# A change to a kernel

A Trainium2 kernel in Tile. Each change is traced through the code before it is run; then its result is given, and at the end why.

## The inputs

From the reference program:

~~~python
D_MODEL = 2048
BATCH = 1
SEQ = 256
DEPTH = 1
MEM_LEN = 256
D_MIX = 2 * D_MODEL
GM_WIDTH = D_MODEL // 2 * 2 // 2 * 2 // 2
GM_WIDTH = D_MIX // 2
GM_GROUPS = 4
GM_CHUNK = 128
SSM_WIDTH = D_MIX - GM_WIDTH
SSM_HEADDIM = 64
SSM_HEADS = SSM_WIDTH // SSM_HEADDIM
SSM_GROUPS = 8
SSM_STATE = 128
SSM_CONV = 4
SSM_CHUNK = 128
SSM_CONV_CH = SSM_WIDTH + 2 * SSM_GROUPS * SSM_STATE
IN_COLS = 2 * GM_WIDTH + SSM_WIDTH + SSM_CONV_CH + SSM_HEADS
XA_HEADS = 4
XA_HEADDIM = D_MODEL // XA_HEADS
D_FF = 5632
EPS = 1e-6
kernel_name = "hybrid_gmlp_ssd_macaron_memxattn"
_drawn_inputs = setup_inputs
def setup_inputs(seed: int = 0) -> dict:
    key = jax.random.key(seed)
    ks = jax.random.split(key, 32)
    f32 = jnp.float32
    def nrm(k, shape, scale):
        return jax.random.normal(k, shape, f32) * scale
    def gain(k, shape):
        return 1.0 + 0.1 * jax.random.normal(k, shape, f32)
    L = DEPTH
    dt0 = jnp.exp(jax.random.uniform(ks[12], (L, SSM_HEADS), f32) * (np.log(0.1) - np.log(0.001)) + np.log(0.001))
    dt_bias = dt0 + jnp.log(-jnp.expm1(-dt0))
    return {
        "x": nrm(ks[0], (BATCH, SEQ, D_MODEL), 1.0),
        "mem": nrm(ks[1], (BATCH, MEM_LEN, D_MODEL), 1.0),
        "ffn1_norm": gain(ks[2], (L, D_MODEL)),
        "ffn1_w_gu": nrm(ks[3], (L, D_MODEL, 2 * D_FF), D_MODEL ** -0.5),
        "ffn1_w_down": nrm(ks[4], (L, D_FF, D_MODEL), D_FF ** -0.5),
        "mix_norm": gain(ks[5], (L, D_MODEL)),
        "w_in": nrm(ks[6], (L, D_MODEL, IN_COLS), D_MODEL ** -0.5),
        "gm_v_norm": gain(ks[7], (L, GM_WIDTH)),
        "gm_w_s": nrm(ks[8], (L, GM_GROUPS, GM_CHUNK, GM_CHUNK), GM_CHUNK ** -0.5),
        "gm_b_s": gain(ks[9], (L, GM_GROUPS, GM_CHUNK)),
        "ssm_conv_w": nrm(ks[10], (L, SSM_CONV, SSM_CONV_CH), SSM_CONV ** -0.5),
        "ssm_conv_b": nrm(ks[11], (L, SSM_CONV_CH), 0.02),
        "ssm_dt_bias": dt_bias,
        "ssm_a_log": jnp.log(jax.random.uniform(ks[13], (L, SSM_HEADS), f32, 1.0, 16.0)),
        "ssm_d": gain(ks[14], (L, SSM_HEADS)),
        "ssm_norm": gain(ks[15], (L, SSM_WIDTH)),
        "w_out": nrm(ks[16], (L, D_MIX, D_MODEL), D_MIX ** -0.5),
        "xa_norm": gain(ks[17], (L, D_MODEL)),
        "mem_norm": gain(ks[18], (L, D_MODEL)),
        "xa_w_q": nrm(ks[19], (L, D_MODEL, D_MODEL), D_MODEL ** -0.5),
        "xa_w_kv": nrm(ks[20], (L, D_MODEL, 2 * D_MODEL), D_MODEL ** -0.5),
        "xa_w_o": nrm(ks[21], (L, D_MODEL, D_MODEL), D_MODEL ** -0.5),
        "ffn2_norm": gain(ks[22], (L, D_MODEL)),
        "ffn2_w_gu": nrm(ks[23], (L, D_MODEL, 2 * D_FF), D_MODEL ** -0.5),
        "ffn2_w_down": nrm(ks[24], (L, D_FF, D_MODEL), D_FF ** -0.5),
        "final_norm": gain(ks[25], (D_MODEL,)),
    }
def setup_inputs(seed=0):
    import zlib
    import numpy as np
    out = dict(_drawn_inputs(seed))
    spreads = {}
    factors = {'ssm_conv_b': 3.972, 'xa_norm': 7.312, 'mem_norm': 5.096, 'ffn2_norm': 6.719}
    for name, (base, spread) in spreads.items():
        noise = np.random.default_rng([zlib.crc32(name.encode()), seed]).standard_normal(out[name].shape)
        drawn = base * np.exp(spread * noise) if base else spread * noise
        out[name] = __import__('jax').numpy.asarray(drawn.astype(out[name].dtype))
    for name, factor in factors.items():
        out[name] = (out[name] * factor).astype(out[name].dtype)
    return out
~~~

## The kernel

This version passes the check below. Parts that the changes do not touch are left out, as marked.

~~~python
from contextlib import ExitStack
import concourse.bass as bass
import concourse.tile as tile
from concourse import mybir
from concourse.masks import make_identity
from concourse._compat import with_exitstack
F32 = mybir.dt.float32
F32R = mybir.dt.float32r
AF = mybir.ActivationFunctionType
ALU = mybir.AluOpType
AX = mybir.AxisListType
PSUM = bass.MemoryType.PSUM
DRAM = bass.MemoryType.DRAM
P = 128
D = 2048
S = 256
NT = S // P
DFF = 5632
GM = 2048
SSM = 2048
HEADS = 32
HD = 64
GROUPS = 8
REP = HEADS // GROUPS
CONV = 4
XH = 4
XD = D // XH
EPS = 1e-6
BIG = 3.0e38
NC = 512
KG = 4
KP = 2
LOG1P_TERMS = 9
C_FFN1, C_MIX, C_SSM, C_XA, C_MEM, C_FFN2 = (16 * i for i in range(6))
C_CW = 96
C_CB = C_CW + 128
C_GB = C_CB + 32
N_COLS = C_GB + 4
@with_exitstack
def hybrid_layer(ctx: ExitStack, tc: tile.TileContext, x, mem, w_gu1, w_dn1, w_in, w_s, w_out,
                 w_q, w_kv, w_o, w_gu2, w_dn2, cols, rows, gm_vn, fin, out):
    nc = tc.nc
    const = ctx.enter_context(tc.tile_pool(name="const", bufs=1))
    wraw = ctx.enter_context(tc.tile_pool(name="wraw", bufs=3))
    whigh = ctx.enter_context(tc.tile_pool(name="whigh", bufs=3))
    wlow = ctx.enter_context(tc.tile_pool(name="wlow", bufs=2))
    wsum = ctx.enter_context(tc.tile_pool(name="wsum", bufs=1))
    wshigh = ctx.enter_context(tc.tile_pool(name="wshigh", bufs=1))
    wslow = ctx.enter_context(tc.tile_pool(name="wslow", bufs=1))
    big = ctx.enter_context(tc.tile_pool(name="big", bufs=12))
    tmp = ctx.enter_context(tc.tile_pool(name="tmp", bufs=6))
    small = ctx.enter_context(tc.tile_pool(name="small", bufs=2))
    mm = ctx.enter_context(tc.tile_pool(name="mm", bufs=8, space=PSUM))
    dram = ctx.enter_context(tc.tile_pool(name="dram", bufs=1, space=DRAM))
    steps, put_off = [0], []
    def pe(ins):
        return tc.keep_in_program_order(ins)
    def matmul(out, lhsT, rhs, start=False, stop=False):
        return pe(nc.tensor.matmul(out, lhsT=lhsT, rhs=rhs, start=start, stop=stop))
    def transpose(out, in_, identity):
        return pe(nc.tensor.transpose(out=out, in_=in_, identity=identity))
    def later(fn, by=1):
        put_off.append((steps[0] + by, len(put_off), fn))
    def step(shut=False, of=1):
        steps[0] += of
        for job in sorted(put_off, key=lambda j: j[:2]):
            if job[0] <= steps[0] and not shut:
                put_off.remove(job)
                job[2]()
    def slot(shape, dtype, name):
        return big.tile(shape, dtype, name=name, tag="slot")
    def half_k(dtype, name):
        return tmp.tile([P, NC], dtype, name=name, tag="t2k")
    def side(name):
        return mm.tile([P, NC], F32, name=name, tag="bank")
    h = [const.tile([P, NT, NC], F32, name=f"h{n}") for n in range(4)]
    x_v = x.rearrange("(t p) d -> p t d", p=P)
    def x_load(i, queue=nc.sync):
        c = i * KP * P
        queue.dma_start(out=h[c // NC][:, :, c % NC:c % NC + KP * P], in_=x_v[:, :, c:c + KP * P])
    x_load(0, nc.scalar)
    col = const.tile([P, N_COLS], F32, name="col")
    nc.scalar.dma_start(out=col, in_=cols)
    x_load(2, nc.scalar)
    warm = const.tile([P, 1], F32, name="warm")
    nc.vector.memset(warm, 0.0)
    nc.scalar.activation(warm, warm, AF.Silu)
    rowb = const.tile([P, 3, HEADS], F32, name="rowb")
    nc.gpsimd.dma_start(out=rowb, in_=rows.rearrange("(o r) h -> o r h", o=1).broadcast_to([P, 3, HEADS]))
    ident = const.tile([P, P], F32, name="ident")
    make_identity(nc, ident)
    ones = const.tile([P, P], F32, name="ones")
    nc.gpsimd.memset(ones, 1.0)
    neghalf = const.tile([P, NT], F32, name="neghalf")
    nc.gpsimd.memset(neghalf, -0.5)
    pair = const.tile([2 * HEADS, HEADS], F32, name="pair")
    nc.gpsimd.tensor_tensor(out=pair, in0=ident[:2 * HEADS, :HEADS], in1=ident[:2 * HEADS, HEADS:2 * HEADS], op=ALU.add)
    PLAIN = {(0, 0): 0, (0, 1): 1, (1, 0): 2, (1, 1): 3}
    FOR_SUMS = {(0, 0): 0, (1, 0): 1, (1, 1): 2, (0, 1): 3}
    def load(w, r0, cs, at, fine=False):
        raw = wraw.tile([P, 2 * KP, NC], F32, name="raw")
# ... lines 102 to 118 left out
        return raw
    def behind(instructions):
        order = ExitStack()
        for ins in instructions:
            order.enter_context(tc.issue_after(ins))
        return order
    def high(pool, x, n):
        t = pool.tile([P, 2 * KP, NC], F32R, name="hi")
        nc.scalar.copy(out=t[:, :n], in_=x[:, :n])
        return t
    last_split = []
    def split_op(**kw):
        with behind(last_split):
            last_split[:] = [nc.vector.tensor_tensor(**kw).ins]
    def low(pool, x, hi, n):
        t = pool.tile([P, 2 * KP, NC], F32R, name="lo")
        split_op(out=t[:, :n], in0=x[:, :n], in1=hi[:, :n].bitcast(F32), op=ALU.subtract)
        return t
    def split(raw, fine=False):
        if not fine:
            hi = high(whigh, raw, 2 * KP)
            return hi, low(wlow, raw, hi, 2 * KP)
        hi = whigh.tile([P, 2 * KP, NC], F32R, name="hi")
        lo = wlow.tile([P, 2 * KP, NC], F32R, name="lo")
        for b in range(2 * KP):
            nc.scalar.copy(out=hi[:, b], in_=raw[:, b])
            split_op(out=lo[:, b], in0=raw[:, b], in1=hi[:, b].bitcast(F32), op=ALU.subtract)
        return hi, lo
    def split_sums(raw):
        t = wsum.tile([P, 4, NC], F32, name="sum")
        split_op(out=t[:, 0:2], in0=raw[:, 0:3:2], in1=raw[:, 3:4].broadcast_to([P, 2, NC]), op=ALU.add)
        split_op(out=t[:, 2], in0=t[:, 0], in1=raw[:, 2], op=ALU.add)
        split_op(out=t[:, 3], in0=t[:, 2], in1=raw[:, 1], op=ALU.add)
        hi = high(whigh, raw, 3)
        lo = low(wlow, raw, hi, 3)
        thi = high(wshigh, t, 4)
        tlo = low(wslow, t, thi, 4)
        return [(hi[:, i], lo[:, i]) for i in range(3)] + [(thi[:, i], tlo[:, i]) for i in range(4)]
    ready = {}
    def proj_tok(w, r0, xts, cs, evac, kts=D // P):
        n = kts // KP
        ps = {}
        for i in range(n):
            hi, lo = split(load(w, r0 + i * KP * P, cs, PLAIN))
            order = [(t, k) for k in range(KP) for t in range(NT)]
            if i in (0, n - 1):
                order.sort()
            for t, k in order:
                if t not in ps:
                    ps[t] = [side("acc") for _ in range(2)]
                kt = i * KP + k
                xh, xl = tokens(xts[i], k, t)
                first, last = kt == 0, kt == n * KP - 1
                for j in range(2):
                    matmul(ps[t][j], xh, hi[:, 2 * k + j], start=first)
                    matmul(ps[t][j], xh, lo[:, 2 * k + j])
                for j in range(2):
                    matmul(ps[t][j], xl, hi[:, 2 * k + j], stop=last)
                if last:
                    evac(t, ps[t])
            step()
    SOWN = {"m2": (2, 1), "m3": (7, 2), "m4": (3, 6)}
    SHARED = {"m1": (0, 0), "m6": (6, 5), "m5": (5, 3), "m7": (4, 4)}
    HOME = {(0, 0): "m2", (0, 1): "m3", (1, 0): "m4", (1, 1): "c11"}
    def tokens(x, k, t=None):
        f, n = (0, NT) if t is None else (t, 1)
        if len(x.shape) == 4:
            return tuple(x[:, i, 2 * k + f:2 * k + f + n].rearrange("p f s -> p (f s)") for i in range(2))
        return tuple(x[:, k, i * S + f * P:i * S + (f + n) * P] for i in range(2))
    def proj_sum(w, r0, xps, kinds, cs, mid, evac, order=None, fine=0):
        n = len(kinds)
        order = list(range(n)) if order is None else order
        s_at = [m for m, i in enumerate(order) if kinds[i] == "S"]
        c_at = [m for m, i in enumerate(order) if kinds[i] == "C"]
        banks = {}
        def product(name, pairs, stop):
            start = name not in banks
            if start:
                banks[name] = side("acc")
            seq = [x for ah, al, bh, bl in pairs for x in ((ah, bh), (ah, bl), (al, bh))]
            for m, (a, b) in enumerate(seq):
                matmul(banks[name], a, b, start=start and m == 0, stop=stop and m == len(seq) - 1)
        for m, i in enumerate(order):
            end = m == n - 1
            key = (id(w), r0, i, cs)
# ... lines 204 to 217 left out
            else:
                x = xps[i]
                with behind(xps.made[i] if m < fine else ()):
                    hi, lo = split(raw, m < fine)
                turns = [((t, j), range(KP)) for t, j in HOME]
                if m < fine:
                    turns = [((t, j), (k,)) for k in range(KP) for j in range(2) for t in range(NT)]
                for a, ((t, j), ks) in enumerate(turns):
                    name = HOME[t, j]
                    product(name, [(*tokens(x, k, t), hi[:, 2 * k + j], lo[:, 2 * k + j]) for k in ks],
                            m == (c_at[-1] if name == "c11" else n - 1))
                    if end and ks[-1] == KP - 1:
                        evac(t, j, banks[name])
                    if a == len(turns) // 2 - 1:
                        step(shut=s_at[0] <= m < s_at[-1], of=0.5)
                step(shut=s_at[0] - 1 < m < s_at[-1], of=0.5)
                continue
            step(shut=s_at[0] - 1 < m < s_at[-1])
    def proj_feat(w, xts, n0):
        ps = [side("acc").rearrange("p (c s) -> p c s", c=2) for _ in range(2)]
        for i in range(D // P // (2 * KP)):
            raw = wraw.tile([P, 2 * KP, NC], F32, name="raw")
            nc.sync.dma_start(out=raw, in_=w[2 * i * KP * P:2 * (i + 1) * KP * P, n0:n0 + NC].rearrange(
                "(k p) n -> p k n", p=P))
            hi, lo = split(raw)
            for k in range(2 * KP):
                kt = 2 * i * KP + k
# ... lines 245 to 250 left out
                for c in range(4):
                    cs = slice(c * P, (c + 1) * P)
                    o = ps[c // 2][:, c % 2, :]
                    matmul(o, hi[:, k, cs], xh, start=first and c % 2 == 0)
                    matmul(o, hi[:, k, cs], xl)
                    matmul(o, lo[:, k, cs], xh, stop=last and c % 2 == 1)
            step()
        return ps
    def sum_sq(ss, src):
        junk = half_k(F32, "junk")
        return nc.scalar.activation(junk, src, AF.Square, accum_out=ss)
    def rstd_of(ss, name, r=None):
        n = ss.shape[1]
        r = small.tile([P, n], F32, name=f"rstd_{name}", bufs=1) if r is None else r
        ms = small.tile([P, n], F32, name="ms")
        nc.vector.tensor_reduce(out=ms, in_=ss, axis=AX.X, op=ALU.add)
        nc.vector.tensor_scalar(out=ms, in0=ms, scalar1=1.0 / D, scalar2=EPS, op0=ALU.mult, op1=ALU.add)
        nc.gpsimd.tensor_tensor(out=r, in0=ms, in1=neghalf[:, :n], op=ALU.pow)
        return r
    def to_operand(srcs, dst, q, c0=None, of=None):
        of = q if of is None else of
        ps = side("tpose").rearrange("p (k s) -> p k s", k=2)
        for k in range(2):
            for t in range(NT):
                transpose(out=ps[:, k, t * P:(t + 1) * P],
                          in_=srcs[t][:, (of + k) * P:(of + k + 1) * P], identity=ident)
        if c0 is None:
            hi = nc.scalar.copy(out=dst[:, q:q + 2, :S], in_=ps)
            lo = nc.vector.tensor_tensor(out=dst[:, q:q + 2, S:], in0=ps,
                                         in1=dst[:, q:q + 2, :S].bitcast(F32), op=ALU.subtract)
        else:
            scs = [col[:, c0 + of + k:c0 + of + k + 1] for k in range(2)]
            for k in range(2):
                hi = nc.scalar.activation(dst[:, q + k, :S], ps[:, k, :], AF.Copy, scale=scs[k])
            for k in range(2):
                lo = nc.vector.scalar_tensor_tensor(out=dst[:, q + k, S:], in0=ps[:, k, :], scalar=scs[k],
                                                    in1=dst[:, q + k, :S].bitcast(F32),
                                                    op0=ALU.mult, op1=ALU.subtract)
        return hi.ins, lo.ins
    def operand_later(srcs, to, name, c0=None, by=1):
        def half(q):
            if q == 0:
                to.append(slot([P, KG, 2 * S], F32R, name))
            return to_operand(srcs, to[at], q, c0)
        at = len(to) + sum(1 for o in owed if o is to)
        owed.append(to)
        def first():
            owed.remove(to)
            assert len(to) == at
            half(0)
            later(lambda: half(2), by=0)
        later(first, by)
    owed = []
    class Pieces(dict):
        def __init__(self, kinds, name, donor=None):
            self.kinds, self.name, self.half, self.made, self.donor = kinds, name, None, {}, donor
        def add(self, srcs, q, c0):
            return self.put(len(self), srcs, q, c0)
        def home(self, at):
            kind, donor = self.kinds[at], self.donor
            if self.half is None and donor is not None and len(donor) == len(donor.kinds):
                self.half, donor.half = donor.half, None
            if kind == "S":
                dst = slot([P, 2, 8, P], F32R, self.name + "s")
            elif self.half is None:
                two = slot([P, 2, KP, 2 * S], F32R, self.name)
                dst, self.half = two[:, 0], two[:, 1]
            else:
                dst, self.half = self.half, None
            self[at] = dst
            return dst
        def put(self, at, srcs, q, c0):
            dst = self.home(at)
            if self.kinds[at] == "C":
                self.made[at] = to_operand(srcs, dst, 0, c0, q)
                return
            ps = side("tpose").rearrange("p (f s) -> p f s", f=4)
            for f in range(4):
                k, t = divmod(f, 2)
                transpose(out=ps[:, f], in_=srcs[t][:, (q + k) * P:(q + k + 1) * P], identity=ident)
            self.made[at] = self.sums(dst, ps, None if c0 is None else c0 + q)
        def sums(self, dst, ps, c0=None):
            a = half_k(F32, "forms").rearrange("p (f s) -> p f s", f=4)
            if c0 is None:
                nc.scalar.copy(out=a, in_=ps)
            else:
# ... lines 337 to 339 left out
            b = half_k(F32, "forms").rearrange("p (f s) -> p f s", f=4)
            nc.vector.tensor_tensor(out=b[:, 0:2], in0=a[:, 1:2].broadcast_to([P, 2, P]), in1=a[:, 0:4:3], op=ALU.subtract)
            nc.vector.tensor_tensor(out=b[:, 2], in0=a[:, 0], in1=b[:, 1], op=ALU.subtract)
            nc.vector.tensor_tensor(out=b[:, 3], in0=a[:, 2], in1=b[:, 2], op=ALU.subtract)
            for x, f0, f1 in ((a, 0, 4), (b, 4, 8)):
                hi = nc.scalar.copy(out=dst[:, 0, f0:f1], in_=x)
                lo = nc.vector.tensor_tensor(out=dst[:, 1, f0:f1], in0=x, in1=dst[:, 0, f0:f1].bitcast(F32),
                                             op=ALU.subtract)
            return hi.ins, lo.ins
        def later(self, srcs, c0=None, by=1):
            for q in (0, 2):
                later(lambda q=q: self.add(srcs, q, c0), by)
    class Normed:
        def __init__(self, name, c0, kinds=None, bys=None):
            self.bys = bys
            self.name, self.c0 = name, c0
            self.xts = [] if kinds is None else Pieces(kinds, f"xp_{name}")
            self.ss = small.tile([P, NT, 4], F32, name=f"ss_{name}", bufs=1)
            self.rstd = small.tile([P, NT], F32, name=f"rstd_{name}", bufs=1)
        def chunk(self, n, by=1):
            srcs = [h[n][:, t, :] for t in range(NT)]
            if isinstance(self.xts, Pieces):
                for i in (2 * n, 2 * n + 1):
                    later(lambda i=i: self.xts.put(i, srcs, i % 2 * KP, self.c0 + n * KG),
                          self.bys.get(i, by))
                later(lambda: self.stats(n), 3)
            else:
                operand_later(srcs, self.xts, f"xt_{self.name}{n}", self.c0 + n * KG, by)
                self.stats(n)
        def stats(self, n):
            for t in range(NT):
                sum_sq(self.ss[:, t, n:n + 1], h[n][:, t, :])
            if n == 3:
                rstd_of(self.ss, self.name, self.rstd)
    def axpy(y, a, x):
        return nc.vector.scalar_tensor_tensor(out=y, in0=x, scalar=a, in1=y, op0=ALU.mult, op1=ALU.add)
    def parts_of(banks):
        m1, m6, m5, m7 = banks
        a, z, y, y2 = (half_k(F32, "part") for _ in range(4))
        nc.scalar.copy(out=a, in_=m1)
        total(z, m6, a, ALU.subtract)
        total(y, m5, z)
        total(z, m7, z)
        total(y2, m7, y)
        return a, y, z, y2
    def add_sum(w, r0, xps, kinds, order, scale, done=None, each=None):
        for n in (0, 2):
            def mid(banks):
                m1, m6, m5, m7 = banks
                a, v, y = (half_k(F32, "part") for _ in range(3))
                nc.scalar.copy(out=a, in_=m1)
                total(v, m6, a, ALU.subtract)
                axpy(h[n][:, 0, :], scale, a)
                total(y, m5, v)
                total(v, m7, v)
                axpy(h[n + 1][:, 0, :], scale, y)
                total(y, m7, y)
                axpy(h[n][:, 1, :], -scale, v)
                axpy(h[n + 1][:, 1, :], scale, y)
            def evac(t, j, ps):
                ins = axpy(h[n + j][:, t, :], scale, ps)
                if each is not None:
                    each(n + j, t, ins)
            proj_sum(w, r0, xps, kinds[n // 2], (n * NC, (n + 1) * NC), mid, evac, order)
            if done is not None:
                done(n)
                done(n + 1)
    def total(out, a, b, op=ALU.add):
        nc.vector.tensor_tensor(out=out, in0=a, in1=b, op=op)
    def column_pair(w, xps, kinds, order, c, take):
        parts = {}
        def mid(banks):
            parts.update(enumerate(parts_of(banks)))
        def evac(t, j, ps):
            x = parts[2 * t + j]
            total(x, ps, x, ALU.subtract if (t, j) == (1, 0) else ALU.add)
            take(j, t, x)
        proj_sum(w, 0, xps, kinds, (c, c + NC), mid, evac, order)
    GU_KINDS, GU_ORDER = "CSCSCSCC", [0, 2, 1, 4, 3, 6, 5, 7]
    FIRST_KINDS, FIRST = "CCCCCSCC", [0, 2, 4, 6, 1, 3, 5, 7]
    DN_KINDS = {5: ("CCSCSCSCCC", None), 6: ("CCCCSCCSCCSS", [0, 1, 4, 2, 10, 3, 7, 5, 11, 6, 8, 9])}
    def ffn(nrm, w_gu, w_dn, done=None, each=None, fine=0):
        for c_from, c_to in ((0, 5), (5, 11)):
            kinds, turn = DN_KINDS[c_to - c_from]
            hts = Pieces(kinds, "hid", nrm.xts)
            for c in range(c_from, c_to):
                m = {}
                gs = []
                def mid(banks):
                    m["m1"], m["y"], m["z"], m["y2"] = parts_of(banks)
                def evac(t, j, ps):
                    g, u = (m["z"], m["y2"]) if t else (m["m1"], m["y"])
                    if j == 0:
                        total(g, ps, g, ALU.subtract if t else ALU.add)
                        nc.scalar.activation(g, g, AF.Silu, scale=nrm.rstd[:, t:t + 1])
                        return
                    total(u, ps, u)
                    nc.vector.scalar_tensor_tensor(out=g, in0=u, scalar=nrm.rstd[:, t:t + 1], in1=g,
                                                   op0=ALU.mult, op1=ALU.mult)
                    gs.append(g)
                if c == 0:
                    proj_sum(w_gu, 0, nrm.xts, FIRST_KINDS, (c * NC, DFF + c * NC), mid, evac, FIRST, fine)
                else:
                    proj_sum(w_gu, 0, nrm.xts, GU_KINDS, (c * NC, DFF + c * NC), mid, evac, GU_ORDER)
                hts.later(gs)
            last = c_to == 11
            add_sum(w_dn, c_from * NC, hts, (kinds, kinds), turn, 0.5, done if last else None, each if last else None)
    BYS = {4: 1, 6: 1.5, 5: 2.5, 7: 3}
    n1 = Normed("ffn1", C_FFN1, GU_KINDS)
    def first_load(i, fine=False):
        ready[id(w_gu1), 0, i, (0, DFF)] = load(w_gu1, i * KP * P, (0, DFF), PLAIN, fine)
# ... lines 451 to 457 left out
    def x_operand(i):
        n, q = i // 2, i % 2 * KP
        n1.xts.put(i, [h[n][:, t, :] for t in range(NT)], q, n1.c0 + n * KG)
    idle = const.tile([P, S], F32, name="idle")
    nc.vector.memset(idle, 0.0)
    def keep_busy(n):
        ps = side("idle")
        for i in range(n):
            matmul(ps[:, :S], idle[:, :P], idle, start=True, stop=True)
    keep_busy(3)
    x_operand(0)
    keep_busy(2)
    for i, by in ((2, 0.5), (4, 1), (6, 1.5), (1, 2), (3, 2.5), (5, 3), (7, 3.5)):
        later(lambda i=i: x_operand(i), by=by)
    for n in range(4):
        later(lambda n=n: n1.stats(n), by=4 + n / 2)
    MIX_KINDS = "CCCSCSCC"
    nx = Normed("mix", C_MIX, MIX_KINDS, {4: 1, 5: 1, 6: 2, 7: 2})
    ffn(n1, w_gu1, w_dn1, nx.chunk, fine=2)
    misc = wsum.tile([P, 4, NC], F32, name="sum").rearrange("p a n -> p (a n)")
    btok = misc[:, :1024].rearrange("p (g n) -> p g n", g=GROUPS)
    wst = misc[:, 1024:1536].rearrange("p (g t) -> p g t", g=4)
    rstd_b, upper, lim = misc[:, 1536:1792], misc[:, 1792:1920], misc[:, 1920:2048]
    misc2 = wshigh.tile([P, 4, NC], F32, name="hi").rearrange("p a n -> p (a n)")
    nc.gpsimd.memset(upper, 1.0)
    nc.gpsimd.affine_select(out=upper, in_=upper, pattern=[[1, P]], compare_op=ALU.is_ge, fill=0.0,
                            base=0, channel_multiplier=-1)
    nc.gpsimd.memset(lim, BIG)
    nc.gpsimd.affine_select(out=lim, in_=lim, pattern=[[1, P]], compare_op=ALU.is_ge, fill=-BIG,
                            base=0, channel_multiplier=-1)
    U0, V0, Z0, X0, B0, DT0 = 0, GM, 2 * GM, 2 * GM + SSM, 2 * GM + 2 * SSM, 2 * GM + 2 * SSM + 2048
    rstd = nx.rstd
    def spread_rstd():
        rb_ps = side("rb")
        for t in range(NT):
            diag = half_k(F32, "diag")
            nc.vector.tensor_scalar(out=diag[:, :P], in0=ident, scalar1=rstd[:, t:t + 1], scalar2=None, op0=ALU.mult)
            matmul(rb_ps[:, t * P:(t + 1) * P], ones, diag[:, :P], start=True, stop=True)
        nc.scalar.copy(out=rstd_b, in_=rb_ps[:, :S])
    later(spread_rstd, by=3)
    PAD = CONV - 1
    xin = [misc2[:, i * 260:i * 260 + PAD + S] for i in range(3)]
# ... lines 500 to 515 left out
    raw_dt = wraw.tile([P, KG, NC], F32, name="raw")
    raw_dt = raw_dt[:, 0, :].rearrange("p (k h) -> p k h", h=HEADS)
    nc.sync.dma_start(out=raw_dt, in_=w_in[:, DT0:DT0 + HEADS].rearrange("(k p) h -> p k h", p=P))
    def raw_dts():
        wd = whigh.tile([P, 2 * KP, NC], F32R, name="hi").rearrange("p a n -> p (a n)")[:, :2 * NC]
        wd = wd.rearrange("p (k h) -> p k h", h=2 * HEADS)
        nc.scalar.copy(out=wd[:, :, :HEADS], in_=raw_dt)
        nc.vector.tensor_tensor(out=wd[:, :, HEADS:], in0=raw_dt, in1=wd[:, :, :HEADS].bitcast(F32), op=ALU.subtract)
        pdt = side("dt")
        for k in range(D // P):
            x, i = nx.xts[k // KP], k % KP
            x = x[:, :, 2 * i:2 * i + 2].rearrange("p h f s -> p h (f s)") if len(x.shape) == 4 else \
                x[:, i].rearrange("p (h s) -> p h s", h=2)
            matmul(pdt[:2 * HEADS, :].rearrange("p (h s) -> p h s", h=2), wd[:, k, :], x,
                   start=(k == 0), stop=(k == D // P - 1))
        dtf = half_k(F32, "dtf")
        nc.scalar.copy(out=dtf[:2 * HEADS, :], in_=pdt[:2 * HEADS, :])
        later(lambda: make_dt(dtf))
    def make_dt(dtf):
        pdt = side("dt").rearrange("p (t h) -> p t h", t=NT)
        for t in range(NT):
            for i in range(2):
                matmul(pdt[:, t, :HEADS], dtf[:2 * HEADS, i * S + t * P:i * S + (t + 1) * P], pair,
                       start=(i == 0), stop=(i == 1))
        for t in range(NT):
            raw_ins = nc.vector.scalar_tensor_tensor(out=dt[:, t, :], in0=pdt[:, t, :HEADS], scalar=rstd[:, t:t + 1],
                                           in1=rowb[:, 0, :], op0=ALU.mult, op1=ALU.add)
        sp = [small.tile([P, NT, HEADS], F32, name=f"sp{i}", bufs=1) for i in range(3)]
        ex = small.tile([P, NT + 1, HEADS], F32, name="ex", bufs=1)
        nc.scalar.activation(ex[:, :NT, :], dt, AF.Abs)
        with behind([raw_ins.ins]):
            nc.vector.tensor_scalar(out=ex[:, NT, :], in0=rowb[:, 1, :], scalar1=-1.0, scalar2=None, op0=ALU.mult)
        nc.scalar.activation(ex, ex, AF.Exp, scale=-1.0)
        eabs, aexp = ex[:, :NT, :], ex[:, NT, :]
# ... lines 550 to 557 left out
        nc.vector.scalar_tensor_tensor(out=sp[2], in0=sp[2], scalar=1.0, in1=sp[0], op0=ALU.add, op1=ALU.mult)
        nc.vector.tensor_scalar(out=dt, in0=dt, scalar1=0.0, scalar2=None, op0=ALU.max)
        nc.vector.scalar_tensor_tensor(out=dt, in0=sp[2], scalar=2.0, in1=dt, op0=ALU.mult, op1=ALU.add)
        dta = sp[0]
        for t in range(NT):
            nc.vector.scalar_tensor_tensor(out=dta[:, t, :], in0=dt[:, t, :], scalar=-1.0, in1=aexp,
                                           op0=ALU.mult, op1=ALU.mult)
        later(lambda: make_cum(dta), by=4)
    dt = small.tile([P, NT, HEADS], F32, name="dt", bufs=1)
    cum = small.tile([P, NT, HEADS], F32, name="cum", bufs=1)
    ecum = small.tile([P, HEADS], F32, name="ecum", bufs=1)
    cum_rows = dram.tile([NT, HEADS * P], F32, name="cum_rows")
    def make_cum(dta):
        cts = []
        for t in range(NT):
            cps = side("cps")
            matmul(cps[:HEADS, :P], dta[:, t, :], upper, start=True, stop=True)
            ct = half_k(F32, "cumt")
            nc.scalar.copy(out=ct[:HEADS, :P], in_=cps[:HEADS, :P])
            nc.gpsimd.dma_start(out=cum_rows[t].rearrange("(h l) -> h l", h=HEADS), in_=ct[:HEADS, :P])
            cts.append(ct)
        later(lambda: cum_tokens(cts))
    def cum_tokens(cts):
        for t in range(NT):
            cps = side("cps")
            transpose(out=cps[:, :HEADS], in_=cts[t][:HEADS, :P], identity=ident[:HEADS, :HEADS])
            nc.vector.tensor_copy(out=cum[:, t, :], in_=cps[:, :HEADS])
        nc.scalar.activation(ecum, cum[:, 1, :], AF.Exp)
    bt = slot([P, GROUPS, S], F32, "bt")
    ctr = slot([P, GROUPS, S], F32, "ct")
    def b_tokens(q):
        ps = side("tpose")
        for i in range(4):
            transpose(out=ps[:, i * P:(i + 1) * P], in_=bt[:, q * 4 + i, :P], identity=ident)
        nc.any.tensor_copy(out=btok[:, q * 4:q * 4 + 4, :], in_=ps.rearrange("p (g n) -> p g n", n=P))
    for c in range(4):
        ps = proj_feat(w_in, nx.xts, B0 + c * NC)
        if c == 0:
            later(raw_dts)
        dst = bt if c < 2 else ctr
        for i in range(4):
            conv_silu(ps[i // 2][:, i % 2, :], 16 + c * 4 + i, dst[:, (c % 2) * 4 + i, :])
        if c < 2:
            later(lambda c=c: b_tokens(c), by=2)
    y = [slot([P, HEADS, HD], F32, f"y{t}") for t in range(NT)]
    def x_tokens(c, i0, xf):
        tps = side("tpose").rearrange("p (t k s) -> p t k s", t=NT, k=2)
        for t in range(NT):
            for i in range(2):
                transpose(out=tps[:, t, i, :], in_=xf[:, i, t * P:(t + 1) * P], identity=ident)
        for t in range(NT):
            h0 = (c * 4 + i0) * 2
            nc.any.tensor_copy(out=y[t][:, h0:h0 + 4, :],
                               in_=tps[:, t].rearrange("p k (h d) -> p (k h) d", d=HD))
    for c in range(4):
        ps = proj_feat(w_in, nx.xts, X0 + c * NC)
        for i0 in (0, 2):
            xf = half_k(F32, "xf").rearrange("p (k s) -> p k s", k=2)
            for i in range(2):
                conv_silu(ps[i0 // 2][:, i, :], c * 4 + i0 + i, xf[:, i, :])
            later(lambda c=c, i0=i0, xf=xf: x_tokens(c, i0, xf), by=2 + i0 // 2)
    def per_head(ap, n):
        return ap.unsqueeze(2).broadcast_to([P, ap.shape[1], n])
    dend = small.tile([P, HEADS], F32, name="dend", bufs=1)
    scan = {}
    def scan_start(t, j):
        hs = slice(j * 16, j * 16 + 16)
        if j == 0:
            scan["xdt"] = scan[f"xdt{t}"] = xdt = slot([P, HEADS, HD], F32, "xdt")
            nc.vector.tensor_tensor(out=xdt, in0=y[t], in1=per_head(dt[:, t, :], HD), op=ALU.mult)
            nc.vector.tensor_tensor(out=y[t], in0=y[t], in1=per_head(rowb[:, 2, :], HD), op=ALU.mult)
        dec = wshigh.tile([P, 16, P], F32, name="hi")
        nc.gpsimd.dma_start(
            out=dec.rearrange("p h l -> p (h l)"),
            in_=cum_rows[t:t + 1, j * 16 * P:(j + 1) * 16 * P].broadcast_to([P, 16 * P]))
        if t == 0:
            nc.vector.tensor_tensor(out=dend[:, hs], in0=dec[:, :, P - 1], in1=cum[:, t, hs], op=ALU.subtract)
        nc.vector.tensor_tensor(out=dec, in0=dec, in1=per_head(cum[:, t, hs], P), op=ALU.subtract)
        nc.vector.tensor_tensor(out=dec, in0=dec, in1=lim.unsqueeze(1).broadcast_to([P, 16, P]), op=ALU.min)
        nc.scalar.activation(dec, dec, AF.Exp)
        sc = side("scores").rearrange("p (g l) -> p g l", l=P)
        for i in range(4):
            matmul(sc[:, i, :], bt[:, j * 4 + i, t * P:(t + 1) * P], ctr[:, j * 4 + i, t * P:(t + 1) * P],
                   start=True, stop=True)
        dec4 = dec.rearrange("p (g r) l -> p g r l", r=REP)
        nc.vector.tensor_tensor(out=dec4, in0=dec4, in1=sc.unsqueeze(2).broadcast_to([P, 4, REP, P]),
                                op=ALU.mult)
        scan["dec"] = dec
    def scan_apply(t, j):
        dec, xdt = scan["dec"], scan["xdt"]
        for q in range(2):
            yp = side("yp").rearrange("p (h d) -> p h d", d=HD)
            for i in range(8):
                hh = q * 8 + i
                matmul(yp[:, i, :], dec[:, hh, :], xdt[:, j * 16 + hh, :], start=True, stop=True)
            ys = y[t][:, j * 16 + q * 8:j * 16 + q * 8 + 8, :]
            nc.vector.tensor_tensor(out=ys, in0=yp, in1=ys, op=ALU.add)
        if j == 0:
            return
        if t == 0:
            nc.scalar.activation(dend, dend, AF.Exp)
            nc.vector.tensor_tensor(out=xdt, in0=xdt, in1=per_head(dend, HD), op=ALU.mult)
            later(scan_states, by=2)
        else:
            for q in range(4):
                yo = side("yo")
                for i in range(2):
                    g = q * 2 + i
                    matmul(yo[:, i * S:(i + 1) * S], ctr[:, g, P:], scan["states"][:, g, :], start=True, stop=True)
                tq = half_k(F32, "yoff").rearrange("p (h d) -> p h d", d=HD)
                nc.vector.tensor_tensor(out=tq, in0=yo.rearrange("p (h d) -> p h d", d=HD),
                                        in1=per_head(ecum[:, q * 8:q * 8 + 8], HD), op=ALU.mult)
                ys = y[t][:, q * 8:q * 8 + 8, :]
                nc.vector.tensor_tensor(out=ys, in0=ys, in1=tq, op=ALU.add)
    def scan_states():
        scan["states"] = states = wslow.tile([P, GROUPS, REP * HD], F32, name="lo")
        xdt = scan["xdt0"]
        for q in range(4):
            st = side("st").rearrange("p (g d) -> p g d", g=2)
            for i in range(2):
                g = q * 2 + i
                matmul(st[:, i, :], btok[:, g, :], xdt[:, g * REP:(g + 1) * REP, :], start=True, stop=True)
            nc.any.tensor_copy(out=states[:, q * 2:q * 2 + 2, :], in_=st)
    wsr = half_k(F32, "wsr").rearrange("p (g s) -> p g s", g=4)
    nc.gpsimd.dma_start(out=wsr, in_=w_s.rearrange("g t s -> t g s"))
    def gate_weights():
        ps = side("tpose")
        for g in range(4):
            transpose(out=ps[:, g * P:(g + 1) * P], in_=wsr[:, g, :], identity=ident)
        nc.scalar.copy(out=wst, in_=ps.rearrange("p (g t) -> p g t", g=4))
        nc.gpsimd.affine_select(out=wst, in_=wst, pattern=[[0, 4], [1, P]], compare_op=ALU.is_ge, fill=0.0,
                                base=0, channel_multiplier=-1)
    later(gate_weights, by=2)
    v = [slot([P, 4, NC], F32, f"v{t}") for t in range(NT)]
    ss_v = small.tile([P, NT, 4], F32, name="ss_v", bufs=1)
    for i, (by, to) in enumerate(((5, 8), (8, 11), (14, 17), (17, 21))):
        later(lambda i=i: scan_start(i // 2, i % 2), by=by)
        later(lambda i=i: scan_apply(i // 2, i % 2), by=to)
    for c in (0, 2):
        def evac(t, ps):
            for j in range(2):
                nc.scalar.activation(v[t][:, c + j, :], ps[j], AF.Gelu_apprx_tanh, scale=rstd[:, t:t + 1])
                sum_sq(ss_v[:, t, c + j:c + j + 1], v[t][:, c + j, :])
        proj_tok(w_in, 0, nx.xts, (V0 + c * NC, V0 + (c + 1) * NC), evac)
    wss = []
    def mixed_weights():
        rstd_v = rstd_of(ss_v, "v")
        for t in range(NT):
            w1 = half_k(F32, "wss").rearrange("p (g t) -> p g t", g=4)
            nc.vector.tensor_scalar(out=w1, in0=wst, scalar1=rstd_v[:, t:t + 1], scalar2=None, op0=ALU.mult)
            wss.append(w1)
    def make_mixed(g):
        wn = half_k(F32, "wn")
        nc.gpsimd.dma_start(out=wn, in_=gm_vn[:, g * NC:(g + 1) * NC].broadcast_to([P, NC]))
        for t in range(NT):
            mx = side("mixed")
            matmul(mx, wss[t][:, g, :], v[t][:, g, :], start=True, stop=True)
            nc.vector.tensor_tensor(out=v[t][:, g, :], in0=mx, in1=wn, op=ALU.mult)
    mixed_weights()
    for g in range(4):
        later(lambda g=g: make_mixed(g), by=2 + g)
    OUT_KINDS = "CCCCSCSC", "SCSCSCSC"
    ats = Pieces(OUT_KINDS[0], "at")
    for c in (0, 2):
        gss = [[], []]
        def gate(j, t, g, x):
            nc.scalar.activation(g, x, AF.Gelu_apprx_tanh, scale=rstd[:, t:t + 1])
            nc.vector.scalar_tensor_tensor(out=g, in0=v[t][:, c + j, :],
                                           scalar=col[:, C_GB + c + j:C_GB + c + j + 1],
                                           in1=g, op0=ALU.add, op1=ALU.mult)
            gss[j].append(g)
        def evac(t, ps):
            for j in range(2):
                gate(j, t, half_k(F32, "gate"), ps[j])
        if c == 0:
            proj_tok(w_in, 0, nx.xts, (U0 + c * NC, U0 + (c + 1) * NC), evac)
        else:
            column_pair(w_in, nx.xts, MIX_KINDS, None, U0 + c * NC, lambda j, t, x: gate(j, t, x, x))
        for j in range(2):
            ats.later(gss[j], by=1 + j)
    ss_m = small.tile([P, NT, 4], F32, name="ss_m", bufs=1)
    for c in (0, 2):
        def take(j, t, g):
            nc.scalar.activation(g, g, AF.Silu, scale=rstd[:, t:t + 1])
            ys = y[t][:, (c + j) * 8:(c + j + 1) * 8, :].rearrange("p h d -> p (h d)")
            nc.vector.tensor_tensor(out=ys, in0=ys, in1=g, op=ALU.mult)
            sum_sq(ss_m[:, t, c + j:c + j + 1], ys)
# ... lines 745 to 747 left out
    def m_operand(c):
        gs = []
        for t in range(NT):
            ys = y[t][:, c * 8:c * 8 + 8, :].rearrange("p h d -> p (h d)")
            nc.vector.tensor_scalar(out=ys, in0=ys, scalar1=rstd_m[:, t:t + 1], scalar2=None, op0=ALU.mult)
            gs.append(ys)
        mts.later(gs, C_SSM + c * KG)
    for c in range(4):
        later(lambda c=c: m_operand(c), by=1 + c)
    XA_KINDS = "CCCCCSCS"
    na = Normed("xa", C_XA, XA_KINDS, {4: 1, 6: 1, 5: 1.5, 7: 2})
    class Both:
        made = {}
        def __getitem__(self, i):
            return ats[i] if i < 8 else mts[i - 8]
    add_sum(w_out, 0, Both(), ("CCCCCCSC" + OUT_KINDS[1], OUT_KINDS[0] + OUT_KINDS[1]), None, 1.0, na.chunk)
    def split_to(dst, src):
        nc.scalar.copy(out=dst[:, :, :S], in_=src)
        nc.vector.tensor_tensor(out=dst[:, :, S:], in0=src, in1=dst[:, :, :S].bitcast(F32), op=ALU.subtract)
    def prep_mem():
        ms = [slot([P, 4, NC], F32, f"mem{t}") for t in range(NT)]
        ss_mem = small.tile([P, NT, 4], F32, name="ss_mem", bufs=1)
        for t in range(NT):
            nc.gpsimd.dma_start(out=ms[t].rearrange("p c n -> p (c n)"), in_=mem[t * P:(t + 1) * P, :])
            for c in range(4):
                sum_sq(ss_mem[:, t, c:c + 1], ms[t][:, c, :])
        rstd_mem = rstd_of(ss_mem, "mem")
        for t in range(NT):
            nc.vector.tensor_scalar(out=ms[t], in0=ms[t], scalar1=rstd_mem[:, t:t + 1], scalar2=None, op0=ALU.mult)
        return ms
    MEM_KINDS = "CCCCCCSS"
    XA_ORDER, MEM_ORDER = [0, 1, 2, 3, 5, 4, 7, 6], [0, 1, 2, 3, 6, 4, 7, 5]
    qts, kts, mem_ts = [], [], Pieces(MEM_KINDS, "memt")
    def by_head(to, name):
        got = {}
        def take(j, t, x):
            got[j, t] = x
            if t == 1:
                operand_later([got[j, 0], got[j, 1]], to, name, by=1 + j / 2)
        return take
    for hd in (0, 2):
# ... lines 789 to 791 left out
        for c in ((0, 1), (2, 3))[hd // 2]:
            mem_ts.later([ms[t][:, c, :] for t in range(NT)], C_MEM + c * KG, by=2)
    lscale = small.tile([P, NT], F32, name="lscale", bufs=1)
    nc.vector.tensor_scalar(out=lscale, in0=na.rstd, scalar1=float(XD) ** -0.5, scalar2=None, op0=ALU.mult)
    pts = []
    def attend(hd, kt):
# ... lines 798 to 804 left out
        mx = small.tile([P, NT], F32, name="mx")
# ... lines 806 to 808 left out
        sm = small.tile([P, NT], F32, name="sm")
# ... lines 810 to 813 left out
        for t in range(NT):
            nc.vector.tensor_scalar(out=pr[:, t, :], in0=pr[:, t, :], scalar1=sm[:, t:t + 1], scalar2=None, op0=ALU.mult)
        later(lambda: turn_probs(hd, pr), by=1.5)
    def turn_probs(hd, pr):
        tps = side("tpose").rearrange("p (m s) -> p m s", m=2)
        for m in range(2):
            for t in range(NT):
                transpose(out=tps[:, m, t * P:(t + 1) * P], in_=pr[:, t, m * P:(m + 1) * P], identity=ident)
        if hd % 2 == 0:
            pts.append(slot([P, 2, 2, 2 * S], F32R, "pts"))
        split_to(pts[hd // 2][:, hd % 2], tps)
    for hd in (0, 2):
        column_pair(w_kv, mem_ts, MEM_KINDS, MEM_ORDER, hd * XD, by_head(kts, "kt"))
        for j in range(2):
            later(lambda hd=hd + j: attend(hd, kts[hd]), by=2 + j / 2)
    O_KINDS = "CCCSCSCC"
    ots = Pieces(O_KINDS, "ot")
    def weigh(hd, vv, q):
        op = side("o").rearrange("p (k s) -> p k s", k=2)
        for k in range(2):
            fs = slice((q * 2 + k) * P, (q * 2 + k + 1) * P)
            for m in range(NT):
                pt = pts[hd // 2][:, hd % 2, m, :]
                matmul(op[:, k, :], vv[:, m, 0, fs], pt[:, :S], start=(m == 0), stop=False)
                matmul(op[:, k, :], vv[:, m, 0, fs], pt[:, S:])
                matmul(op[:, k, :], vv[:, m, 1, fs], pt[:, :S], start=False, stop=(m == NT - 1))
        at = len(ots)
        dst = ots.home(at)
        if O_KINDS[at] == "C":
            split_to(dst, op)
        else:
            ots.sums(dst, op.rearrange("p k (t s) -> p (k t) s", t=NT))
    for hd in (0, 2):
        vvs = [slot([P, 2, 2, XD], F32R, "vv") for _ in range(2)]
        def take(j, m, x):
            nc.scalar.copy(out=vvs[j][:, m, 0, :], in_=x)
            nc.vector.tensor_tensor(out=vvs[j][:, m, 1, :], in0=x, in1=vvs[j][:, m, 0, :].bitcast(F32),
                                    op=ALU.subtract)
        column_pair(w_kv, mem_ts, MEM_KINDS, MEM_ORDER, D + hd * XD, take)
        for j in range(2):
            for q in range(2):
                later(lambda hd=hd, j=j, q=q, vv=vvs[j]: weigh(hd + j, vv, q), by=1 + j)
    n2 = Normed("ffn2", C_FFN2, GU_KINDS, BYS)
    add_sum(w_o, 0, ots, (O_KINDS, O_KINDS), None, 1.0, n2.chunk)
    ss_f = small.tile([P, NT, 4], F32, name="ss_f", bufs=1)
# ... lines 859 to 861 left out
    def finish(n, t, added):
        if n not in fws:
            fws[n] = half_k(F32, "fw")
            nc.gpsimd.dma_start(out=fws[n], in_=fin[:, n * NC:(n + 1) * NC].broadcast_to([P, NC]))
        squares = sum_sq(ss_f[:, t, n:n + 1], h[n][:, t, :])
        if n < 2 or t == 0:
            nc.vector.tensor_tensor(out=h[n][:, t, :], in0=h[n][:, t, :], in1=fws[n], op=ALU.mult)
        if n == 2:
            pre[t] = small.tile([P, 1], F32, name=f"pre{t}", bufs=1)
# ... lines 871 to 874 left out
        if t:
            with behind([added.ins, squares.ins]):
                scale_first.pop()()
        r = small.tile([P, 1], F32, name=f"rstd_f{t}", bufs=1)
        ms = small.tile([P, 1], F32, name="ms")
        nc.vector.tensor_scalar(out=ms, in0=ss_f[:, t, 3:4], scalar1=1.0 / D, scalar2=pre[t], op0=ALU.mult, op1=ALU.add)
        nc.gpsimd.tensor_tensor(out=r, in0=ms, in1=neghalf[:, :1], op=ALU.pow)
        def scale(m):
            o = h[m][:, t, :]
            if m < 2:
                nc.scalar.mul(o, o, r)
            elif t:
                nc.vector.scalar_tensor_tensor(out=o, in0=o, scalar=r, in1=fws[m], op0=ALU.mult, op1=ALU.mult)
            else:
                nc.vector.tensor_scalar(out=o, in0=o, scalar1=r, scalar2=None, op0=ALU.mult)
            queue = nc.sync if m > 1 else nc.scalar if t else nc.gpsimd
            queue.dma_start(out=o_v[:, t, m * NC:(m + 1) * NC], in_=o)
        def scale_all():
            for m in (3, 0, 2, 1):
                scale(m)
# ... lines 895 to 898 left out
    ffn(n2, w_gu2, w_dn2, each=finish)
    assert not put_off
def kernel(**inputs):
    import numpy as np
# ... lines 903 to 905 left out
    def per_partition(v):
        return np.ascontiguousarray(v.reshape(-1, P).T)
# ... lines 908 to 919 left out
    args = {k: nc.dram_tensor(f"in_{k}", v.shape, mybir.dt.from_np(v.dtype), kind="ExternalInput").ap()
            for k, v in arrays.items()}
    out = nc.dram_tensor("out_0", (S, D), F32, kind="ExternalOutput").ap()
    with tile.TileContext(nc) as tc:
        hybrid_layer(tc, *args.values(), out)
    r = run_bass_kernel_spmd(nc, [{f"in_{k}": v for k, v in arrays.items()}], core_ids=[0])
    return r.results[0]["out_0"].reshape(1, S, D)
~~~

## The check

Each version is built for the chip and then run in the instruction-level simulator with its race detector on. The run must end, and the outputs must be finite and agree with the reference within bounds. A version can fail by a data race, a semaphore race, a deadlock, NaN or inf, wrong values, a read of memory that it has not written, or a refusal by the build. The simulator fills memory that was never written with NaN and refuses most reads of bytes that still belong to an earlier tile. Tile gives a tile its slot at its first write; tiles of one tag take their slots in the order in which the code first writes them, while other ready work may be reordered; a deadlock over slots is found when the kernel is built.

## Change 1, to the kernel above

~~~diff
--- before.py
+++ after.py
@@ -620,29 +620,37 @@
         return ap.unsqueeze(2).broadcast_to([P, ap.shape[1], n])
     dend = small.tile([P, HEADS], F32, name="dend", bufs=1)
     scan = {}
-    def scan_start(t, j):
-        hs = slice(j * 16, j * 16 + 16)
+    def scan_op(**kw):
+        with behind(last_split):
+            nc.vector.tensor_tensor(**kw)
+    def scan_inputs(t, j):
         if j == 0:
-            scan["xdt"] = scan[f"xdt{t}"] = xdt = slot([P, HEADS, HD], F32, "xdt")
-            nc.vector.tensor_tensor(out=xdt, in0=y[t], in1=per_head(dt[:, t, :], HD), op=ALU.mult)
-            nc.vector.tensor_tensor(out=y[t], in0=y[t], in1=per_head(rowb[:, 2, :], HD), op=ALU.mult)
-        dec = wshigh.tile([P, 16, P], F32, name="hi")
+            scan["xdt"] = scan[f"xdt{t}"] = slot([P, HEADS, HD], F32, "xdt")
+            scan_op(out=scan["xdt"], in0=y[t], in1=per_head(dt[:, t, :], HD), op=ALU.mult)
+        else:
+            scan_op(out=y[t], in0=y[t], in1=per_head(rowb[:, 2, :], HD), op=ALU.mult)
+    def scan_load(t, j):
+        scan["dec"] = dec = wshigh.tile([P, 16, P], F32, name="hi")
         nc.gpsimd.dma_start(
             out=dec.rearrange("p h l -> p (h l)"),
             in_=cum_rows[t:t + 1, j * 16 * P:(j + 1) * 16 * P].broadcast_to([P, 16 * P]))
+    def scan_decay(t, j):
+        dec, hs = scan["dec"], slice(j * 16, j * 16 + 16)
         if t == 0:
-            nc.vector.tensor_tensor(out=dend[:, hs], in0=dec[:, :, P - 1], in1=cum[:, t, hs], op=ALU.subtract)
-        nc.vector.tensor_tensor(out=dec, in0=dec, in1=per_head(cum[:, t, hs], P), op=ALU.subtract)
-        nc.vector.tensor_tensor(out=dec, in0=dec, in1=lim.unsqueeze(1).broadcast_to([P, 16, P]), op=ALU.min)
+            scan_op(out=dend[:, hs], in0=dec[:, :, P - 1], in1=cum[:, t, hs], op=ALU.subtract)
+        scan_op(out=dec, in0=dec, in1=per_head(cum[:, t, hs], P), op=ALU.subtract)
+    def scan_limit(t, j):
+        dec = scan["dec"]
+        scan_op(out=dec, in0=dec, in1=lim.unsqueeze(1).broadcast_to([P, 16, P]), op=ALU.min)
         nc.scalar.activation(dec, dec, AF.Exp)
+    def scan_scores(t, j):
+        dec = scan["dec"]
         sc = side("scores").rearrange("p (g l) -> p g l", l=P)
         for i in range(4):
             matmul(sc[:, i, :], bt[:, j * 4 + i, t * P:(t + 1) * P], ctr[:, j * 4 + i, t * P:(t + 1) * P],
                    start=True, stop=True)
         dec4 = dec.rearrange("p (g r) l -> p g r l", r=REP)
-        nc.vector.tensor_tensor(out=dec4, in0=dec4, in1=sc.unsqueeze(2).broadcast_to([P, 4, REP, P]),
-                                op=ALU.mult)
-        scan["dec"] = dec
+        scan_op(out=dec4, in0=dec4, in1=sc.unsqueeze(2).broadcast_to([P, 4, REP, P]), op=ALU.mult)
     def scan_apply(t, j):
         dec, xdt = scan["dec"], scan["xdt"]
         for q in range(2):
@@ -657,7 +665,7 @@
         if t == 0:
             nc.scalar.activation(dend, dend, AF.Exp)
             nc.vector.tensor_tensor(out=xdt, in0=xdt, in1=per_head(dend, HD), op=ALU.mult)
-            later(scan_states, by=2)
+            later(scan_states, by=1)
         else:
             for q in range(4):
                 yo = side("yo")
@@ -690,9 +698,22 @@
     later(gate_weights, by=2)
     v = [slot([P, 4, NC], F32, f"v{t}") for t in range(NT)]
     ss_v = small.tile([P, NT, 4], F32, name="ss_v", bufs=1)
-    for i, (by, to) in enumerate(((5, 8), (8, 11), (14, 17), (17, 21))):
-        later(lambda i=i: scan_start(i // 2, i % 2), by=by)
-        later(lambda i=i: scan_apply(i // 2, i % 2), by=to)
+    for t, j, first_input, at in ((0, 0, 2, (1, 4, 5, 6, 8)), (0, 1, None, (8, 10, 11, 12, 14)),
+                                  (1, 0, 16, (14, 15, 17, 18, 20)), (1, 1, None, (20, 22, 23, 24, 26))):
+        if first_input is not None:
+            later(lambda t=t: scan_inputs(t, 0), by=first_input)
+            later(lambda t=t: scan_inputs(t, 1), by=first_input + 1)
+        order = [scan_load, scan_decay, scan_limit, scan_scores, scan_apply]
+        if j or t:
+            order, at = order[1:], at[1:]
+        if (t, j) != (1, 1):
+            n = divmod(2 * t + j + 1, 2)
+            order, at = order + [scan_load], at + at[-1:]
+            turns = list(zip(order[:-1], at)) + [(lambda _t, _j, n=n: scan_load(*n), at[-1])]
+        else:
+            turns = list(zip(order, at))
+        for fn, by in turns:
+            later(lambda fn=fn, t=t, j=j: fn(t, j), by=by)
     for c in (0, 2):
         def evac(t, ps):
             for j in range(2):
~~~

### Trace

1. The diff, in order.
 - `scan_op`: new wrapper, a VectorE `tensor_tensor` inside `behind(last_split)`.
 - `scan_inputs(t, j)`: allocates `xdt` (pool `big`, tag `slot`) and reads `y[t]` when j is 0; scales `y[t]` in place by `rowb` when j is 1.
 - `scan_load`: `dec` in `wshigh` tag `hi` (one slot), filled by DMA from `cum_rows`.
 - `scan_decay`, `scan_limit`, `scan_scores`: the old body cut in three, touching `dend`, `cum`, `lim` and one PSUM bank.
 - `scan_apply`: `scan_states` moves from `by=2` to `by=1`.
 - The scheduling loop: new offsets for all jobs, with a chained `scan_load`.

2. Schedule by hand. Let T be `steps[0]` when the loop runs.
 - (0,0): inputs 2 and 3, load 1, decay 4, limit 5, scores 6, apply 8, then `scan_load(0,1)` at 8.
 - (0,1): `at[1:]` gives decay 10, limit 11, scores 12, apply 14, then load(1,0) at 14.
 - (1,0): inputs 16 and 17, decay 15, limit 17, scores 18, apply 20, load(1,1) at 20.
 - (1,1): decay 22, limit 23, scores 24, apply 26.
 `divmod(2 * t + j + 1, 2)` gives (0,1), (1,0), (1,1). The lambda binds `n=n` and takes two ignored arguments. Five functions against five offsets, or four against four, so `zip` drops nothing.

3. Does a chained load run before the apply that still reads `dec`? Both are at 8. `step` sorts by `(step, len(put_off))`, and the apply is appended just before the load, so it has the lower number. `scan_apply` takes `scan["dec"]` first, then the load rebinds it. The single `wshigh` slot is requested after the last traced reader. Closed.

4. Are `cum_rows` and `cum` ready for load at T+1? In the B loop each `proj_feat` makes `D // P // (2 * KP)` = 4 steps. `raw_dts` is queued after c = 0, runs one step later, `make_dt` one after, `make_cum` four after, `cum_tokens` one after: about 7 steps beyond c = 0, with 12 B steps and 16 X steps left. The writes are traced long before T. The earlier `wshigh` tile `misc2` backs `xin`, and the last `conv_silu` call is traced before T. Lines of `conv_silu` are left out, but its calls are not deferred. Closed.

5. Who writes `y[t]` before the new early read? Writers are `x_tokens`, queued by
 `later(lambda c=c, i0=i0, xf=xf: x_tokens(c, i0, xf), by=2 + i0 // 2)`.
 First trip, c=0, i0=0: `h0 = (0*4+0)*2 = 0`, heads 0..3. A middle trip, c=2, i0=0: h0 = 16, heads 16..19. The last two: c=3, i0=0 gives h0 = 24, heads 24..27, offset 2; c=3, i0=2 gives h0 = 28, heads 28..31, offset 3.
 The c=3 jobs are queued after the last `proj_feat` has made its steps. Until the scheduling loop come only function definitions, `dend`, `scan`, `wsr` with its DMA, `later(gate_weights, by=2)`, and the `v` and `ss_v` allocations. None calls `step`. So `steps[0]` is the same T for both: heads 24..27 are written at T+2 and heads 28..31 at T+3.

6. When is the first read? `later(lambda t=t: scan_inputs(t, 0), by=first_input)` with `first_input` = 2 puts it at T+2. `step()` in `proj_tok` advances by 1 and runs jobs with `job[0] <= steps[0]`. At T+2: `x_tokens(3,0)`, `gate_weights`, `scan_inputs(0,0)`. At T+3: `x_tokens(3,2)`, then `scan_inputs(0,1)`. The read
 `scan_op(out=scan["xdt"], in0=y[t], in1=per_head(dt[:, t, :], HD), op=ALU.mult)`
 covers all 32 heads of `y[0]`, [128, 32, 64]. Heads 28..31, 1 KiB per partition, have no write traced yet.

7. Could some dependency still hold the read back? Dependencies follow traced accesses; a later write to `y[0][:, 28:32]` becomes a write after read, ordered behind this read. `behind(last_split)` adds only an edge to an earlier split. No line preloads `y`. So reordering cannot make the read valid. The old `scan_start(0, 0)` sat at 5, after 3, which is why it was safe.

8. What do those bytes hold? `y` comes from `big`, 12 slots of tag `slot`, already cycled by the `ffn` operands. `y[0]` took its slot at the first `x_tokens` write, but heads 28..31 of it have never been written under that tile. They are leftovers of an earlier tile, or never-written memory if the slot was unused. The simulator refuses the former and fills the latter with NaN; either is a read without its producer.

9. Is t = 1 affected? Its inputs run at 16 and 17, after T+3, and apply(1,0) at 20. `scan["xdt"]` is rebound at 16, after apply(0,1) at 14. `scan_states` at 15 reads `scan["xdt0"]`. Closed.

10. Does `big` still fit? `nx.xts` takes 3 shared C slots and 2 S slots, plus `bt`, `ctr`, two `y`, two `v`, and `xdt`: 12. `xdt` for t=1 is first written at 16, after `scan_states` at 15 read the old one. From T+25 `ats` needs slots; `bt` is last read by scores at 24, so one is free. The second C pair, at 26, sorts ahead of apply(1,1) and waits for `xdt` or `ctr`. The waiting transposes hold at most two banks beside four accumulators, leaving room for `yp`. No cycle is shown by the printed lines, though the margin is thin.

11. Does apply(1,1) at 26 collide with S blocks of `column_pair`? The V and first U projections make 8 + 8 + 8 = 24 steps; then m = 0 and m = 1 reach 26, and `shut` starts at m = 3. `wshigh` and `wslow` are wanted by `split_sums` at m = 3, after the apply. `lim` and `btok` are last read at 23 and 15. Lines 204 to 217 are left out. Closed on what is printed.

12. Operand legality: all `scan_op` calls are VectorE; only `scan_scores` has a PSUM input, `sc`, its single one. The Trainium skill's PSUM page allows at most one PSUM tensor input for VectorE, so this is met.

13. Weighing. The certain fault is step 6: `scan_inputs(0, 0)` reads heads 28..31 of `y[0]` one step before `x_tokens(3, 2)` writes them, on every schedule. The slot pressure of step 10 is only a possibility. The forecast is a read of unwritten bytes or another tile's bytes, met before any output is compared.

Verdict before the run: it reads memory that it has not written, or goes out of bounds (chance of passing: 4 in 100).

### Result

The version read memory that it had not written, or went out of bounds.

~~~text
RuntimeError: Attempt to read data for sbuf tensor y0_6400 (id: 758) accessed memory that's potentially conflicting with
  - hid_3133 (line 71, id: 396)
~~~

## Trying a fix

Steps 5 and 6 found it: the refused `y0_6400` is `y[0]`, read whole at T+2 before `x_tokens(3, 2)` at T+3; `hid_3133` is an earlier slot holder, as step 8 allows. The first `first_input`, 2, must be 3, keeping the split and its order.

~~~diff
--- before.py
+++ after.py
@@ -699,5 +699,5 @@
     v = [slot([P, 4, NC], F32, f"v{t}") for t in range(NT)]
     ss_v = small.tile([P, NT, 4], F32, name="ss_v", bufs=1)
-    for t, j, first_input, at in ((0, 0, 2, (1, 4, 5, 6, 8)), (0, 1, None, (8, 10, 11, 12, 14)),
+    for t, j, first_input, at in ((0, 0, 3, (1, 4, 5, 6, 8)), (0, 1, None, (8, 10, 11, 12, 14)),
                                   (1, 0, 16, (14, 15, 17, 18, 20)), (1, 1, None, (20, 22, 23, 24, 26))):
         if first_input is not None:
~~~

At T+3 `x_tokens(3, 2)` sorts before `scan_inputs(0, 0)`: it was queued earlier, and no `step` removes a job between the two. The in-place scaling moves to T+4, still before the apply at T+8. No tile is added, and `xdt` still precedes `v`. The remaining risk is slot pressure near T+26, where `ats` waits for `xdt` or `ctr` ahead of the last apply; six PSUM banks held leave two, so it probably resolves. Chance of passing: 84 in 100.

The patched version passed the check.

The run confirms that reading `y[0]` at T+3 is late enough; the patched version was not run on a chip. It cures the fault, since every `x_tokens` write is traced before the full read, and adds no more order than needed. It gives up one step of the earlier start, for both input jobs of the first chunk. Queueing the last `x_tokens` job with `by=2`, ahead of the read, would be another place to mend.

## Why change 1 failed

The rule that decides the case is that a read gets dependencies only on writes already traced; Tile builds dependencies from the accesses it has traced so far, and the refusal in the run bears this out. Before the change, `scan_start(0, 0)` at `by=5` came after the last write at T+3. A chip would be harmed too (not run): `xdt` heads 28..31 of the first chunk would be computed from leftover data and reach the output.

The trace in hindsight. The forecast was right, and by the true cause. Steps 5 to 7 decided it. Recounted, one count in step 2 is off: for all but (1,1), `at` has been extended by `at[-1:]`, so `zip(order[:-1], at)` pairs five functions with six offsets, or four with five, and drops the repeated last one. The chained load takes that offset through `at[-1]`, so the schedule listed there still stands. Step 8 left open leftovers or never-written memory; the message settles it as leftovers. Step 1 says that all jobs get new offsets, but `scan_apply(0, 0)` keeps its offset 8; nothing rests on this. The slot pressure of step 10 is also in the patched version, whose second pair of `ats` pieces and apply(1,1) still fall at 26, and it passed, so it is no fault there. Steps 4, 10 and 11 leaned partly on left-out lines of `conv_silu` and `proj_sum`.

To carry over. When a deferred read is moved to an earlier step, compute the step, and the place within that step, of every deferred write that produces bytes it reads, the last one above all, and require each to be traced before the read.
